# A change to a kernel

A Trainium2 kernel in Tile. Each change is traced through the code before it is run; then its result is given, and at the end why.

## The inputs

From the reference program:

~~~python
D_MODEL = 1024
BATCH = 1
SEQ = 512
DEPTH = 2
CHUNK = 64
Q_BLOCK = 128
D_MIX = D_MODEL
N_HEADS = 8
QK_NOPE = 64
QK_ROPE = 32
QK_DIM = QK_NOPE + QK_ROPE
V_DIM = 64
Q_LORA = 384
KV_LORA = 256
ATTN_W = N_HEADS * V_DIM
CONV_W = D_MIX - ATTN_W
CONV_K = 31
D_FF = 2816
ROPE_THETA = 10000.0
EPS = 1e-6
IN_COLS = Q_LORA + KV_LORA + QK_ROPE + 2 * CONV_W
kernel_name = "hymba_mla_conformer_conv_macaron"
_drawn_inputs = setup_inputs
def setup_inputs(seed: int = 0) -> dict:
    key = jax.random.key(seed)
    ks = jax.random.split(key, 24)
    L, D, F = DEPTH, D_MODEL, D_FF
    def w(k, shape, fan_in):
        return jax.random.normal(k, shape, jnp.float32) * (fan_in ** -0.5)
    def gain(k, shape):
        return 1.0 + 0.02 * jax.random.normal(k, shape, jnp.float32)
    def bias(k, shape):
        return 0.02 * jax.random.normal(k, shape, jnp.float32)
    return {
        "x": jax.random.normal(ks[0], (BATCH, SEQ, D), jnp.float32),
        "ffn1_norm": gain(ks[1], (L, D)),
        "ffn1_w_gate": w(ks[2], (L, D, F), D),
        "ffn1_w_up": w(ks[3], (L, D, F), D),
        "ffn1_w_down": w(ks[4], (L, F, D), F),
        "mix_norm": gain(ks[5], (L, D)),
        "w_in": w(ks[6], (L, D, IN_COLS), D),
        "q_latent_norm": gain(ks[7], (L, Q_LORA)),
        "w_uq": w(ks[8], (L, Q_LORA, N_HEADS * QK_DIM), Q_LORA),
        "kv_latent_norm": gain(ks[9], (L, KV_LORA)),
        "w_ukv": w(ks[10], (L, KV_LORA, N_HEADS * (QK_NOPE + V_DIM)), KV_LORA),
        "q_norm": gain(ks[11], (L, QK_DIM)),
        "k_norm": gain(ks[12], (L, QK_DIM)),
        "conv_w": w(ks[13], (L, CONV_K, CONV_W), CONV_K),
        "conv_b": bias(ks[14], (L, CONV_W)),
        "conv_ln_g": gain(ks[15], (L, CONV_W)),
        "conv_ln_b": bias(ks[16], (L, CONV_W)),
        "w_out": w(ks[17], (L, D_MIX, D), D_MIX),
        "ffn2_norm": gain(ks[18], (L, D)),
        "ffn2_w_gate": w(ks[19], (L, D, F), D),
        "ffn2_w_up": w(ks[20], (L, D, F), D),
        "ffn2_w_down": w(ks[21], (L, F, D), F),
        "post_norm": gain(ks[22], (L, D)),
    }
def setup_inputs(seed=0):
    import zlib
    import numpy as np
    out = dict(_drawn_inputs(seed))
    spreads = {}
    factors = {'ffn1_norm': 4.232,
     'mix_norm': 4.034,
     'q_latent_norm': 8.0,
     'kv_latent_norm': 8.0,
     'q_norm': 8.0,
     'k_norm': 8.0,
     'conv_ln_g': 4.113,
     'conv_ln_b': 4.689,
     'ffn2_norm': 5.259}
    for name, (base, spread) in spreads.items():
        noise = np.random.default_rng([zlib.crc32(name.encode()), seed]).standard_normal(out[name].shape)
        drawn = base * np.exp(spread * noise) if base else spread * noise
        out[name] = __import__('jax').numpy.asarray(drawn.astype(out[name].dtype))
    for name, factor in factors.items():
        out[name] = (out[name] * factor).astype(out[name].dtype)
    return out
~~~

## The kernel

This version passes the check below. Parts that the changes do not touch are left out, as marked.

~~~python
from contextlib import ExitStack, nullcontext
import concourse.bass as bass
import concourse.tile as tile
from concourse import mybir
from concourse._compat import with_exitstack
FP = mybir.dt.float32
FR = mybir.dt.float32r
BF = mybir.dt.bfloat16
I32 = mybir.dt.int32
AF = mybir.ActivationFunctionType
ALU = mybir.AluOpType
AX = mybir.AxisListType
P = 128
D = 1024
S = 512
L = 2
KD = D // P
NT = S // P
H = 8
DN = 64
DR = 32
DQ = DN + DR
DV = 64
QL = 384
KVL = 256
CW = 512
CK = 31
F = 2816
NF = F // P
EPS = 1e-6
WC = 1024
HS = S // 2
RING = 35
WIDE = 6
NP = 3
NC = 2
CHUNKS = ((0, 2), (2, 5), (5, 8), (8, 11))
CONV = "DAAD"
AHEAD = 2
PAUSE = 16
SEQ = "q0 R c1 q1 q2 qo k kt tt uq uk c2 c3"
POOLW = "wo"
QFOLD = 0
GLUP = 0
EARLY = "s"
PRELOAD = 1
E1 = 0
YP = 1
E2 = 2
E3 = 3
WOG = 3
WAKE = 10
KS = (0, 2, 4, 6, 1, 3, 5, 7)
WOP = 4
EVP = "DAD"
ORDER = "t0s1p3v4o5"
JOINED = ("b21", "t3", "t4")
VECS = [("g1", 8), ("gm", 8), ("g2", 8), ("gp", 8), ("gql", 3), ("gkl", 2),
        ("cw", 4 * CK), ("cb", 4), ("lg", 4), ("lb", 4), ("gq", 1), ("gk", 1)]
VOFF = {}
_o = 0
for _n, _w in VECS:
    VOFF[_n] = (_o, _w)
    _o += _w
VN = _o
CCOS, CSIN, CID = 0, 64, 128
CN = 256
@with_exitstack
def encoder_kernel(ctx: ExitStack, tc: tile.TileContext, xT, consts, vecs, rgain, wgu1, wd1, wdq1,
                   wcv, wql, wkl, wuq, wkv, wout, wgu2, wd2, wdq2, out):
    nc = tc.nc
    PSUM = bass.MemoryType.PSUM
    cpool = ctx.enter_context(tc.tile_pool(name="const", bufs=1))
    ring = ctx.enter_context(tc.tile_pool(name="ring", bufs=RING))
    tmps = ctx.enter_context(tc.tile_pool(name="tmps", bufs=5))
    wpool = ctx.enter_context(tc.tile_pool(name="w", bufs=4))
    small = ctx.enter_context(tc.tile_pool(name="small", bufs=2))
    psum = ctx.enter_context(tc.tile_pool(name="psum", bufs=7, space=PSUM))
    uid = [0]
    def nm(s):
        uid[0] += 1
        return f"{s}{uid[0]}"
    def slot(dt=FP, w=S):
        return ring.tile([P, w], dt, tag="r", name=nm("r"))
    def tmp(w=S, dt=FP):
        return tmps.tile([P, w], dt, tag="t", name=nm("t"))
    def bank():
        return psum.tile([P, S], FP, tag="ps", name=nm("ps"))
    def tiny(tag, w, dt=FP):
        return small.tile([P, w], dt, tag=tag, name=nm(tag))
    V, A, G, T = nc.vector, nc.scalar, nc.gpsimd, nc.tensor
    x = cpool.tile([P, KD, S], FP, name="x")
    cst = cpool.tile([P, CN], FP, name="cst")
    vec = cpool.tile([P, L, VN], FP, name="vec")
    rg = cpool.tile([P, L, 2, DR], FP, name="rg")
    first_gain = cpool.tile([P, KD], FP, name="first_gain")
    A.dma_start(out=first_gain, in_=vecs[:, 0, VOFF["g1"][0]:VOFF["g1"][0] + KD])
    nc.sync.dma_start(out=x[:, 0, :], in_=xT[0])
    ident = cst[:, CID:CID + P]
    ones = cpool.tile([P, P], FP, name="ones")
    V.memset(ones, 1.0)
    A.activation(tiny("pre", 1), ones[:, 0:1], AF.Silu)
    awake = bank()
    for _ in range(WAKE):
        T.matmul(awake[:, 0:P], ones, ones, start=True, stop=True)
    minus_half = cpool.tile([P, H], FP, name="minus_half")
    V.memset(minus_half, -0.5)
    onesm = cpool.tile([P, P], FP, name="onesm")
    V.memset(onesm, 1.0 / CW)
    mrow = cpool.tile([P, P], BF, name="mrow")
    V.memset(mrow, 0.0)
    V.memset(mrow[0:1, 0:64], 1.0)
    mneg = cpool.tile([P, 64], BF, name="mneg")
    V.memset(mneg, 0.0)
    V.memset(mneg[0:1, :], -1e30)
    def vv(l, name):
        o, w = VOFF[name]
        return vec[:, l, o:o + w]
    def load_w(src, w, kind=""):
        raw = wpool.tile([P, WC], FP, tag="raw", name=nm("raw"), bufs=3)
        nc.sync.dma_start(out=raw[:, :w], in_=src)
        hi = wpool.tile([P, WC], FR, tag="wh", name=nm("wh"))
        order["cast"] = A.copy(hi[:, :w], raw[:, :w]).ins
        lo = low()
        if kind == "sum":
            A.activation(lo[:, :w], raw[:, :w], AF.Copy, scale=-1.0)
            G.dma_start(out=lo[:, :w], in_=src, accum_op=ALU.add)
            return hi, lo
        (G if kind in POOLW.split() else V).tensor_tensor(lo[:, :w], raw[:, :w], hi[:, :w].bitcast(FP),
                                                          ALU.subtract)
        return hi, lo
    def low():
        return wpool.tile([P, WC], FR, tag="wl", name=nm("wl"))
    order = {}
    def mm3(o, lh, ll, rh, rl, first, last, free=False):
        T.matmul(o, lh, rh, start=first, stop=False, skip_group_check=free)
        T.matmul(o, lh, rl, start=False, stop=False, skip_group_check=free)
        order["mm"] = T.matmul(o, ll, rh, start=False, stop=last, skip_group_check=free).ins
        return order["mm"]
    def split(src, made=slot):
        hi, lo = made(FR), made(FR)
        order["high"] = A.copy(hi, src).ins
        order["evicted"] = V.tensor_tensor(lo, src, hi.bitcast(FP), ALU.subtract).ins
        return hi, lo
    def split_scaled(src, scale, w=S, p=P):
        hi, lo = slot(FR, w), slot(FR, w)
        order["split"] = A.activation(hi[:p], src, AF.Copy, scale=scale).ins
        V.scalar_tensor_tensor(lo[:p], src, scale, hi[:p].bitcast(FP), ALU.mult, ALU.subtract)
        return hi, lo
    def rsqrt(y, ve):
        return G.tensor_tensor(y, ve, minus_half[:, 0:y.shape[1]], ALU.pow).ins
    class Stats:
        def __init__(self):
            self.acc = self.tail = None
        def add(self, src, scale=1.0, last=False, eng=None, apart=False):
            if self.acc is None:
                self.acc = slot()
                A.activation(self.acc, src, AF.Square, scale=scale)
                return
            sq = tmp()
            A.activation(sq, src, AF.Square, scale=scale)
            if apart:
                self.tail = sq
                return
            (eng or (V if last else G)).tensor_tensor(self.acc, self.acc, sq, ALU.add)
        def sums(self):
            ps = bank()
            parts = [self.acc] + ([self.tail] if self.tail is not None else [])
            for part in parts:
                for t in range(NT):
                    order["sums"] = T.matmul(ps[:, t:t + 1], part[:, t * P:(t + 1) * P], ones[:, 0:1],
                                             start=part is self.acc and (t == 0 or len(parts) == 1),
                                             stop=part is parts[-1], skip_group_check=len(parts) > 1).ins
            return ps[:, 0:NT]
        def token(self, n):
            self.ve = small.tile([P, NT], FP, tag="vtok", name=nm("vtok"), bufs=4)
            V.tensor_scalar(self.ve, self.sums(), 1.0 / n, EPS, ALU.mult, ALU.add)
            r = small.tile([P, NT], FP, tag="rtok", name=nm("rtok"), bufs=4)
            rsqrt(r, self.ve)
            return r
    def spread(r):
        dg = tmp()
        V.tensor_tensor(dg.rearrange("p (t j) -> p t j", t=NT),
                        ident[:, None, :].to_broadcast([P, NT, P]),
                        r[:, :, None].to_broadcast([P, NT, P]), ALU.mult)
        ps = bank()
        order["spread"] = T.matmul(ps, ones, dg, start=True, stop=True).ins
        return ps
    def spread_sb(r):
        ps = spread(r)
        R = slot()
        A.copy(R, ps)
        return R
    def group(o, w, rhs, ks, n, ts=slice(0, S)):
        for k in ks:
            c = slice(k * P, (k + 1) * P)
            order["product"] = mm3(o, w[0][:, c], w[1][:, c], rhs[k][0][:, ts], rhs[k][1][:, ts], k == 0, k == n - 1)
    def groups(srcs, rhs, ws=None):
        ws = ws or [load_w(src, WC) for src in srcs]
        os = [bank() for _ in srcs]
        for ks in (range(KD - 1), range(KD - 1, KD)):
            for o, w in zip(os, ws):
                group(o, w, rhs, ks, KD)
        return os
    def split_into(q, src, w=WC):
        hi = wpool.tile([P, WC], FR, tag="wh", name=nm("wh"))
        A.copy(hi[:, :w], src[:, :w])
        lo = low()
        order["lo"] = V.tensor_tensor(lo[:, :w], src[:, :w], hi[:, :w].bitcast(FP), ALU.subtract).ins
        return hi, lo
    def ffn(l, gx, norm, wgu, wd, wdq, gain, done, w0=None, halved=KD):
        with tc.tile_pool(name="f", bufs=4) as fpool:
            ffn_body(fpool, l, gx, norm, wgu, wd, wdq, gain, done, w0, halved)
    def ffn_body(fpool, l, gx, norm, wgu, wd, wdq, gain, done, w0, halved):
        def quarter():
            return fpool.tile([P, WC], FP, tag="fr", name=nm("fr"), bufs=4)
        def late():
            return wpool.tile([P, WC], FP, tag="raw", name=nm("raw"), bufs=3)
        def wide(t):
            return t.rearrange("p (j t) -> p j t", j=2)
        def quarters(w, n, first=False):
            a = quarter(), quarter() if first else late(), quarter(), quarter()
            for q in range(4):
                nc.sync.dma_start(out=a[q][:, :n], in_=w[q])
            return *a, late()
        def plain(os, ws, ks):
            for gu, o in enumerate(os):
                for k in ks if o is not None else ():
                    w = ws[k % 2]
                    c = slice(gu * 512 + k // 2 * P, gu * 512 + (k // 2 + 1) * P)
                    mm3(o, w[0][:, c], w[1][:, c], gx[k][0], gx[k][1], k == 0, k == KD - 1)
        def plain_first(os, ws):
            for k in KS:
                for gu, o in enumerate(os):
                    w = ws[k % 2]
                    c = slice(gu * 512 + k // 2 * P, gu * 512 + (k // 2 + 1) * P)
                    mm3(o, w[0][:, c], w[1][:, c], gx[k][0], gx[k][1], k == KS[0], k == KS[-1])
        def plain_out(os, R):
            t = tmp()
            V.tensor_tensor(t, os[0], R, ALU.mult)
            s = tmp()
            A.activation(s, t, AF.Silu)
            u = tmp()
            V.tensor_tensor(u, os[1], R, ALU.mult)
            V.tensor_tensor(u, u, s, ALU.mult)
            return split(u)
        def after(name):
            return tc.issue_after(order[name]) if name in order else nullcontext()
        X = {n: [] for n in ("b11", "b21", "b22", "t1", "t2", "t3", "t4")}
        def operands(R):
            def joined(src):
                both = fpool.tile([P, 2, S], FR, tag="xj", name=nm("xj"), bufs=WIDE)
                A.copy(both[:, :, 0:HS], src)
                V.tensor_tensor(both[:, :, HS:S], src, both[:, :, 0:HS].bitcast(FP), ALU.subtract)
                return both
            def halved(src, own=False):
                hi, lo = (fpool.tile([P, S], FR, tag="xs", name=nm("xs"), bufs=2) if own else slot(FR)
                          for _ in range(2))
                h3, l3 = (v.rearrange("p (j t) -> p j t", j=2) for v in (hi, lo))
                A.copy(h3, src)
                V.tensor_tensor(l3, src, h3.bitcast(FP), ALU.subtract)
                return hi, lo
            def diff(a, b, op=ALU.subtract):
                t = tmp().rearrange("p (j t) -> p j t", j=2)
                V.tensor_tensor(t, a, b, op)
                return t
            for i in range(2):
                e, o = wide(quarter()), wide(quarter())
                for j in range(2):
                    for par, t in ((0, e), (1, o)):
                        m = 4 * i + 2 * j + par
                        V.scalar_tensor_tensor(t[:, j], x[:, m, :], gain[:, m:m + 1], R, ALU.mult, ALU.mult)
                        yield
                b11, b12, b21, b22 = (v[:, :, h * HS:(h + 1) * HS] for v in (e, o) for h in range(2))
                for n, src in (("b11", b11), ("b21", b21)):
                    X[n].append((joined if n in JOINED else halved)(src))
                    yield
                t3 = diff(b12, b22)
                yield
                t2 = diff(t3, b11)
                yield
                X["t2"].append((joined if "t2" in JOINED else halved)(t2))
                yield
                X["t3"].append((joined if "t3" in JOINED else halved)(t3))
                yield
                t1 = diff(b11, b12)
                yield
                X["t1"].append((joined if "t1" in JOINED else halved)(t1))
                yield
                t4 = diff(b21, t2, ALU.add)
                yield
                X["t4"].append((joined if "t4" in JOINED else halved)(t4))
                yield
                X["b22"].append(halved(b22, i == 1))
                yield
        def product(o, w, n, start, stop):
            with tc.issue_after(order["pe"]):
                for gu in range(2):
                    for k in range(4):
                        hi, lo = X[n][k // 2]
                        t = slice(k % 2 * HS, (k % 2 + 1) * HS)
                        c = slice(gu * 512 + k * P, gu * 512 + (k + 1) * P)
                        last = mm3(o[:, gu * HS:(gu + 1) * HS], w[0][:, c], w[1][:, c], hi[:, t], lo[:, t],
                                   start and gu == 0 and k == 0, stop and k == 3, True)
            order["pe"] = last
        def product_joined(os, w, n, start):
            with tc.issue_after(order["pe"]):
                for gu, o in enumerate(os):
                    for k in range(4):
                        both = X[n][k // 2][:, k % 2]
                        c = slice(gu * 512 + k * P, gu * 512 + (k + 1) * P)
                        T.matmul(o, w[0][:, c], both, start=start and k == 0, stop=False, skip_group_check=True)
                        last = T.matmul(o[:, 0:HS], w[1][:, c], both[:, 0:HS], start=False, stop=k == 3,
                                        skip_group_check=True).ins
            order["pe"] = last
        def parts(os):
            return [(slice(gu * HS, (gu + 1) * HS), o[:, 0:HS], o[:, HS:S]) for gu, o in enumerate(os)]
        def copied(o, src):
            A.copy(o, src)
            return o
        def subtracted(w, src, n=WC):
            lo = fpool.tile([P, WC], FR, tag="ls", name=nm("ls"), bufs=2)
            A.activation(lo[:, :n], src[:, :n], AF.Copy, scale=-1.0)
            G.dma_start(out=lo[:, :n], in_=w, accum_op=ALU.add)
            return lo
        def summed(w, src, n=WC, lo=None):
            lo = subtracted(w, src, n) if lo is None else lo
            hi = wpool.tile([P, WC], FR, tag="wh", name=nm("wh"))
            A.copy(hi[:, :n], src[:, :n])
            return hi, lo
        def pair(p, quartered):
            a11, a12, a21, a22, s3 = quarters(wgu[l, p], WC, p == CHUNKS[0][1])
            bx, by, bz = bank(), (bank(), bank()), (bank(), bank())
            product(bx, split_into("a11", a11), "b11", True, True)
            a = copied(tmp(), bx)
            product_joined(by, summed(wgu[l, p, 1], a12), "b21", True)
            with after("first"):
                V.tensor_tensor(s3, a11, a21, ALU.add)
                V.tensor_tensor(a21, a21, a22, ALU.add)
                V.tensor_tensor(a11, a11, a21, ALU.add)
                V.tensor_tensor(a12, a12, a11, ALU.add)
            s = tmp()
            for c, main, rest in parts(by):
                V.tensor_tensor(a[:, c], a[:, c], main, ALU.add)
                V.tensor_tensor(a[:, c], a[:, c], rest, ALU.add)
                if c.start == 0:
                    A.activation(s[:, 0:HS], a[:, 0:HS], AF.Silu)
            V.tensor_tensor(s[:, 0:HS], s[:, 0:HS], a[:, HS:S], ALU.mult)
            product(bx, split_into("s2", a11), "t2", False, True)
            r2 = wide(fpool.tile([P, WC], FP, tag="e", name=nm("e"), bufs=1))
            copied(r2[:, 0], bx)
            product_joined(bz, split_into("s3", s3), "t3", True)
            d = tmp()
            for c, main, rest in parts(bz):
                A.copy(d[:, c], main)
                V.tensor_tensor(d[:, c], d[:, c], rest, ALU.add)
            product(bx, split_into("s1", a21), "t1", False, True)
            copied(r2[:, 1], bx)
            order["first"] = V.tensor_tensor(r2[:, 1], d, r2[:, 1], ALU.subtract).ins
            product_joined(bz, summed(wgu[l, p, 3], a22), "t4", False)
            for c, main, rest in parts(bz):
                V.tensor_tensor(r2[:, 0, c], main, r2[:, 0, c], ALU.subtract)
                V.tensor_tensor(r2[:, 0, c], rest, r2[:, 0, c], ALU.add)
            s2 = tmp()
            s2v = s2.rearrange("p (h t) -> p h t", h=2)
            A.activation(s2v, r2[:, :, 0:HS], AF.Silu)
            V.tensor_tensor(s2v, s2v, r2[:, :, HS:S], ALU.mult)
            product(bx, split_into("s4", a12), "b22", False, True)
            A.activation(s[:, HS:S], bx[:, 0:HS], AF.Silu)
            V.tensor_tensor(s[:, HS:S], s[:, HS:S], bx[:, HS:S], ALU.mult)
            if not quartered:
                return [split(s), split(s2)]
            h0, h1 = slice(0, HS), slice(HS, S)
            b = slot(FR)
            A.copy(b[:, h0], s[:, h0])
            V.tensor_tensor(b[:, h1], s[:, h0], b[:, h0].bitcast(FP), ALU.subtract)
            b2 = split(s2)
            u, v = fpool.tile([P, S], FP, tag="u", name=nm("u"), bufs=1), tmp()
            V.tensor_tensor(u[:, h0], s[:, h1], s2[:, h1], ALU.subtract)
            order["u0"] = V.tensor_tensor(u[:, h1], u[:, h0], s[:, h0], ALU.subtract).ins
            V.tensor_tensor(v[:, h0], s[:, h0], s[:, h1], ALU.subtract)
            V.tensor_tensor(v[:, h1], s2[:, h0], u[:, h1], ALU.add)
            us = split(u)
            order["u"] = order["evicted"]
            vs = split(v)
            order["v"], order["vh"] = order["evicted"], order["high"]
            return [{"b11": (b[:, h0], b[:, h1]), "b21": [w[:, h0] for w in b2], "b22": [w[:, h1] for w in b2],
                     "t3": [w[:, h0] for w in us], "t2": [w[:, h1] for w in us],
                     "t1": [w[:, h0] for w in vs], "t4": [w[:, h1] for w in vs]}]
        def down(act, chunk):
            n = 2 * NP * P
            for g in range(2):
                a11, a12, a21, a22, s3 = quarters(wdq[l, g, chunk], n)
                px, py, pz = bank(), bank(), bank()
                def times(o, src, name, start, q=None, lo=None):
                    hi, lo = split_into(name, src, n) if q is None else summed(wdq[l, g, chunk, q], src, n, lo)
                    with tc.issue_after(order["pe"]):
                        for k in range(NP):
                            for i in range(2):
                                c = slice((i * NP + k) * P, (i * NP + k + 1) * P)
                                last = mm3(o[:, i * HS:(i + 1) * HS], hi[:, c], lo[:, c], *act[k][name],
                                           start and k == 0 and i == 0, k == NP - 1, True)
                    order["pe"] = last
                def add(row, h, o, sign):
                    v = x[:, 4 * g + 2 * (1 - row):4 * g + 2 * (1 - row) + 2, h * HS:(h + 1) * HS]
                    return V.scalar_tensor_tensor(v, o.rearrange("p (m t) -> p m t", m=2), 0.5 * sign, v, ALU.mult,
                                                  ALU.add).ins
                times(px, a11, "b11", True)
                with after("u0"):
                    add(0, 0, px, 1)
                times(py, a12, "b21", True, 1)
                with after("u"):
                    add(0, 0, py, 1)
                with after("first") if g else nullcontext():
                    V.tensor_tensor(s3[:, :n], a11[:, :n], a21[:, :n], ALU.add)
                with after("first"):
                    V.tensor_tensor(a21[:, :n], a21[:, :n], a22[:, :n], ALU.add)
                    V.tensor_tensor(a11[:, :n], a11[:, :n], a21[:, :n], ALU.add)
                times(px, a11, "t2", False)
                order["second"] = add(1, 0, px, -1)
                with after("second" if g == 0 else "first"):
                    V.tensor_tensor(a12[:, :n], a12[:, :n], a11[:, :n], ALU.add)
                lo = subtracted(wdq[l, g, chunk, 3], a22, n)
                with after("u"):
                    times(pz, s3, "t3", True)
                add(1, 1, pz, 1)
                with after("v"), after("vh"):
                    times(px, a21, "t1", False)
                    order["first"] = add(1, 1, px, -1)
                    times(pz, a22, "t4", False, 3, lo)
                    add(1, 0, pz, 1)
                with after("v"), after("vh"):
                    times(px, a12, "b22", False)
                add(0, 1, px, 1)
        steps = None
        def scaled(os, R):
            nonlocal steps
            steps = operands(R)
            for o in os:
                act.append(plain_out(o, R))
        def advance(n):
            for _ in range(n):
                next(steps, None)
        for p0, p1 in CHUNKS:
            f0, fn = 2 * p0, 2 * (p1 - p0)
            act = []
            last = p1 == NF // 2
            for p in range(p0, p1):
                if p == 0:
                    os = []
                    for r in range(2):
                        ws = w0[2 * r:2 * r + 2] if w0 else [load_w(wgu[l, p, 2 * r + q], WC) for q in range(2)]
                        os.append([bank(), bank()])
                        if w0 and not r:
                            plain_first(os[r], ws)
                        elif w0:
                            plain(os[r][:1], ws, range(KD))
                            plain([None] + os[r][1:], ws, range(KD // 2))
                            with tc.issue_after(order["mm"]):
                                norm()
                            with after("sums"):
                                plain([None] + os[r][1:], ws, range(KD // 2, KD))
                        else:
                            plain(os[r], ws, range(KD - 1))
                            plain(os[r], ws, range(KD - 1, KD))
                            if not w0:
                                R = norm()
                    if not w0:
                        scaled(os, R)
                elif p < CHUNKS[0][1]:
                    for r in range(2):
                        ws = [load_w(wgu[l, p, 2 * r + q], WC) for q in range(2)]
                        o = [bank(), bank()]
                        if w0 and not r:
                            with tc.issue_after(order["mm"]):
                                plain(o[:1], ws, KS[:KD // 4])
                            with tc.issue_after(order["mm"]):
                                R = norm()
                            with after("spread"):
                                plain(o[:1], ws, KS[KD // 4:])
                                plain([None] + o[1:], ws, range(KD))
                            scaled(os, R)
                        else:
                            plain(o, ws, range(KD))
                        advance(8)
                        act.append(plain_out(o, R))
                else:
                    order.setdefault("pe", order["mm"])
                    act += pair(p, p0 > 0 and not last)
            if p0 and not last:
                down(act, (p0 - CHUNKS[0][1]) // NP)
                continue
            ahead = {}
            if p0 == 0:
                for m in range(3):
                    ahead[m] = bank(), load_w(wd[l, m, :, f0 * P:(f0 + fn) * P], fn * P)
                    group(*ahead[m], act, range(fn - 1), fn)
            for m in range(halved if last else KD):
                if m in ahead:
                    pd, w = ahead[m]
                    group(pd, w, act, range(fn - 1, fn), fn)
                else:
                    pd = bank()
                    group(pd, load_w(wd[l, m, :, f0 * P:(f0 + fn) * P], fn * P), act, range(fn), fn)
                if p0 == 0:
                    advance(2)
                    if norm.after:
                        with tc.issue_after(order["evicted"]):
                            norm.after(m)
                order["evicted"] = V.scalar_tensor_tensor(x[:, m, :], pd, 0.5, x[:, m, :], ALU.mult, ALU.add).ins
                if last:
                    done(m)
            if last:
                ms = range(halved, KD)
                ws = [load_w(wd[l, m, :, f0 * P:(f0 + fn) * P], fn * P) for m in ms]
                for h in range(2):
                    ts = slice(h * HS, (h + 1) * HS)
                    for m, w in zip(ms, ws):
                        pd = bank()
                        group(pd[:, 0:HS], w, act, range(fn), fn, ts)
                        V.scalar_tensor_tensor(x[:, m, ts], pd[:, 0:HS], 0.5, x[:, m, ts], ALU.mult, ALU.add)
                        done(m, h)
            if p0 == 0:
                advance(99)
    def gained(l, name, gx, g=None):
        g = vv(l, name) if g is None else g
        def f(m):
            gx.append(split_scaled(x[:, m, :], g[:, m:m + 1]))
        return f
    def mix(l, gx, norm, done):
        with tc.tile_pool(name="k", bufs=4) as kpool:
            mix_body(kpool, l, gx, norm, done)
    def mix_body(kpool, l, gx, norm, done):
        u, order = [], {}
        def kept(dt=FP):
            return kpool.tile([P, S], dt, tag="m", name=nm("m"), bufs=2 * WIDE)
        ys = [None if kind == "D" else kpool.tile([P, S], FP, tag="y", name=nm("y"), bufs=2) for kind in CONV]
        def glu(pa, pg):
            tg = tmp()
            V.tensor_tensor(tg, pg, R, ALU.mult)
            sg = tmp()
            order["gate"] = A.activation(sg, tg, AF.Sigmoid).ins
            ta = tmp()
            V.tensor_tensor(ta, pa, R, ALU.mult)
            uc = kept()
            (G if GLUP else V).tensor_tensor(uc, ta, sg, ALU.mult)
            u.append(uc)
        def conv_in(c):
            pp = []
            for j in range(2):
                ps = bank()
                group(ps, load_w(wcv[l, 2 * c + j], WC, f"c{c}"), gx, range(KD), KD)
                pp.append(ps)
            glu(*pp)
        gql, gkl = vv(l, "gql"), vv(l, "gkl")
        KW = KVL + DR
        stq = Stats()
        cqT, ckT, pq, scqs, vs = [], [], [], [], []
        ssl, sspe = tiny("ssl", NT), tiny("sspe", NT)
        ckl = [slot().rearrange("p (t c) -> p t c", t=2) for _ in range(NT // 2)]
        cke = tiny("cke", NT * DR).rearrange("p (t d) -> p t d", t=NT)
        q = kpool.tile([P, NT, H, DQ], FP, tag="q", name=nm("q"), bufs=1)
        kn = kpool.tile([P, NT, H, DQ], FP, tag="kn", name=nm("kn"), bufs=1)
        cq, wkl_, sk, ckc, ratio = (tiny(n, NT) for n in ("cq", "wkl", "sk", "ckc", "ratio"))
        ssh = small.tile([P, NT, H], FP, tag="ssh", name=nm("ssh"))
        ssk = small.tile([P, NT, H], FP, tag="ssk", name=nm("ssk"))
        def latent_q(j):
            ps = bank()
            group(ps, load_w(wql[l, j], WC, "q"), gx, range(KD), KD)
            pq.append(ps)
        def latent_q_out():
            for j in range(3):
                cqT.append(split_scaled(pq[j], gql[:, j:j + 1]))
                stq.add(pq[j])
        def latent_k():
# ... lines 576 to 585 left out
            for t in range(NT):
                A.copy(ckl[t // 2][:, t % 2], pk[t][:, :KVL])
                A.copy(cke[:, t], pk[t][:, KVL:KW])
                j = tmp()
                A.activation(j[:, :KVL], pk[t][:, :KVL], AF.Square, accum_out=ssl[:, t:t + 1])
                j = tmp()
                A.activation(j[:, :DR], pk[t][:, KVL:KW], AF.Square, accum_out=sspe[:, t:t + 1])
        tabs = []
        for side in range(2):
            tb = small.tile([P, 4, NT, 16], FP, tag=f"tab{side}", name=nm("tab"), bufs=1)
# ... lines 596 to 600 left out
        def rope(v, tb, h):
# ... lines 602 to 604 left out
            w = nt * h * 16
            s1, s2 = tmp(), tmp()
            for i, src in enumerate((x1, x2, x1, x2)):
                a = (s1, s2)[i // 2][:, i % 2 * w:(i % 2 + 1) * w]
                a = a.rearrange("p (t h j) -> p t h j", t=nt, h=h)
                V.tensor_tensor(a, src, tb[:, i, :, None, :].to_broadcast([P, nt, h, 16]), ALU.mult)
                m.append(a)
            V.tensor_tensor(x1, m[0], m[1], ALU.subtract)
            V.tensor_tensor(x2, m[2], m[3], ALU.add)
        def turn_latent_k():
            for j in range(2):
                ps = bank()
                for t in range(NT):
                    T.transpose(ps[:, t * P:(t + 1) * P], ckl[t // 2][:, t % 2, j * P:(j + 1) * P], ident)
                ckT.append(split_scaled(ps, gkl[:, j:j + 1]))
            rope(cke[:, :, None, :], tabs[1], 1)
        def token_terms():
            vx = norm.st.ve
            V.tensor_scalar(cq, vx, EPS * EPS * DQ, None, ALU.mult)
            V.scalar_tensor_tensor(cq, stq.sums(), EPS * DQ / QL, cq, ALU.mult, ALU.add)
            V.tensor_scalar(wkl_, vx, EPS, None, ALU.mult)
            V.scalar_tensor_tensor(wkl_, ssl, 1.0 / KVL, wkl_, ALU.mult, ALU.add)
            rsqrt(sk, wkl_)
            V.tensor_tensor(ckc, rm, rm, ALU.mult)
            V.tensor_tensor(ckc, ckc, sspe, ALU.mult)
            V.scalar_tensor_tensor(ckc, ckc, EPS * DQ, wkl_, ALU.add, ALU.mult)
            V.tensor_tensor(ratio, rm, sk, ALU.mult)
            V.tensor_tensor(ratio, ratio, wkl_, ALU.mult)
        def queries():
            wq = [load_w(wuq[l, :, k * 768:(k + 1) * 768], 768, "uq") for k in range(3)]
            for t in range(NT):
                for hf in range(2):
                    hs = slice(hf * 4, hf * 4 + 4)
                    ps = bank()
                    for k in range(3):
                        ts_ = slice(t * P, (t + 1) * P)
                        cs = slice(hf * 384, (hf + 1) * 384)
                        mm3(ps[:, :384], cqT[k][0][:, ts_], cqT[k][1][:, ts_],
                            wq[k][0][:, cs], wq[k][1][:, cs], k == 0, k == 2)
                    A.copy(q[:, t, hs], ps[:, :384].rearrange("p (h d) -> p h d", h=4))
                    j = tmp()
                    A.activation(j[:, :384], ps[:, :384], AF.Square)
                    V.tensor_reduce(ssh[:, t, hs], j[:, :384].rearrange("p (h d) -> p h d", h=4),
                                    axis=AX.X, op=ALU.add)
                V.tensor_scalar(ssh[:, t], ssh[:, t], cq[:, t:t + 1], None, ALU.add)
                scq = small.tile([P, H], FP, tag="scq", name=nm("scq"), bufs=5)
# ... lines 651 to 658 left out
        def up_kv(w, t, n=S):
            ts_ = slice(t * P, (t + 1) * P)
            ps = bank()
            for k in range(2):
                cs = slice(k * n, (k + 1) * n)
                mm3(ps, ckT[k][0][:, ts_], ckT[k][1][:, ts_], w[0][:, cs], w[1][:, cs], k == 0, k == 1)
            return ps
        def keys():
            wk = load_w(wkv[l, 0], WC, "uk")
            for t in range(NT):
                ps = up_kv(wk, t)
                A.copy(kn[:, t, :, 0:DN], ps.rearrange("p (h d) -> p h d", h=H))
                j = tmp()
                A.activation(j, ps, AF.Square)
                V.tensor_reduce(ssk[:, t], j.rearrange("p (h d) -> p h d", h=H), axis=AX.X, op=ALU.add)
                V.tensor_scalar(ssk[:, t], ssk[:, t], ckc[:, t:t + 1], None, ALU.add)
                sck = small.tile([P, H], FP, tag="sck", name=nm("sck"))
                order["keys"] = rsqrt(sck, ssk[:, t])
                scp = small.tile([P, H], FP, tag="scp", name=nm("scp"))
# ... lines 678 to 680 left out
                V.tensor_tensor(kn[:, t, :, DN:DQ], cke[:, t, None, :].to_broadcast([P, H, DR]),
                                scp[:, :, None].to_broadcast([P, H, DR]), ALU.mult)
        first = groups([wcv[l, 0], wcv[l, 1]], gx)
        rm = norm()
        for step in SEQ.split():
            if step == "R":
                R = norm()
                glu(*first)
            elif step[0] == "c":
                conv_in(int(step[1]))
# ... lines 691 to 693 left out
        at = []
# ... lines 695 to 698 left out
        def turn(h):
            ps = bank()
            for t in range(NT):
                T.transpose(ps[0:DQ, t * P:(t + 1) * P], q[:, t, h], ident)
            qT = slot()
            A.activation(qT[0:DQ], ps[0:DQ], AF.Copy, scale=gqs[0:DQ])
            ps = bank()
            for t in range(NT):
                order["turned"] = T.transpose(ps[0:DQ, t * P:(t + 1) * P], kn[:, t, h], ident).ins
            kT = slot()
            V.tensor_scalar(kT[0:DQ], ps[0:DQ], gk, None, ALU.mult)
            heads[h]["qk"] = qT, kT
        def scores(h):
            qT, kT = heads[h]["qk"]
            b01, b2, b3 = bank(), bank(), bank()
            if h % 2 == 0:
                heads[h]["sums"] = small.tile([P, NT, 2], FP, tag="sums", name=nm("sums"), bufs=3)
            sums = heads[h - h % 2]["sums"]
            mx = small.tile([P, NT], FP, tag="mx", name=nm("mx"), bufs=3)
# ... lines 718 to 720 left out
            for i in range(NT):
                n = (i + 1) * P
                o = (b01[:, 0:128], b01[:, 128:384], b2[:, 0:384], b3)[i]
                T.matmul(o, qT[0:DQ, i * P:(i + 1) * P], kT[0:DQ, 0:n], start=True, stop=False)
                heads[h]["s"] = T.matmul(o[:, n - 64:n], mrow, mneg, start=False, stop=True).ins
                V.tensor_reduce(mx[:, i:i + 1], o, axis=AX.X, op=ALU.max, negate=True)
                p = ps[i]
# ... lines 728 to 733 left out
        def turn_p(h):
            pi = heads[h]["p"]
            pt = []
            for js, eng in (((0,), EVP[0]), ((1, 3), EVP[1]), ((2,), EVP[2])):
# ... lines 738 to 740 left out
                for j in js:
                    for i in range(j, NT):
                        heads[h]["t"] = T.transpose(ps[:, o:o + P], pi[i][:, j * P:(j + 1) * P], ident).ins
                        o += P
                    pt.append((j, sb[:, o - (NT - j) * P:o]))
                (A.copy if eng == "A" else V.tensor_copy)(sb[:, 0:o], ps[:, 0:o])
            heads[h]["pt"] = [p for _, p in sorted(pt, key=lambda e: e[0])]
        def values(h):
# ... lines 749 to 757 left out
            rs = small.tile([P, NT, 2], FP, tag="rs", name=nm("rs"))
            V.reciprocal(rs, heads[h - 1]["sums"])
            o = tmp()
            V.tensor_tensor(o.rearrange("p (t h d) -> p t h d", t=NT, h=2), po,
                            rs[:, :, :, None].to_broadcast([P, NT, 2, DV]), ALU.mult)
            heads[h]["o"] = o
        def turn_out(h):
            if h % 2 == 0:
                return
            o = heads[h]["o"]
            ps = bank()
            for t in range(NT):
                T.transpose(ps[:, t * P:(t + 1) * P], o[:, t * P:(t + 1) * P], ident)
            at.append(split(ps, kept if len(at) < 2 else slot))
        STAGES = [({"t": turn, "s": scores, "p": turn_p, "v": values, "o": turn_out}[c], int(d)) for c, d in zip(ORDER[::2], ORDER[1::2])]
# ... lines 773 to 793 left out
        for c in range(4):
            kind = CONV[c]
            acc = psum.tile([P, S], FP, tag="cv", name=nm("cv"), bufs=1) if kind == "D" else ys[c]
            tap = lambda k: cw[:, c * CK + k:c * CK + k + 1]
            A.activation(acc, u[c], AF.Identity, scale=tap(CK - 1), bias=cb[:, c:c + 1])
            for k in range(CK - 2, -1, -1):
# ... lines 800 to 803 left out
                pr = kpool.tile([P, S], FP, tag="pr", name=nm("pr"), bufs=3)
# ... lines 805 to 808 left out
                with tc.issue_after(order["keys"]) if s >= PAUSE or c > 1 else nullcontext():
                    order["conv"] = G.tensor_tensor(acc[:, s:], acc[:, s:], pr[:, s:], ALU.add).ins
            if kind == "D":
                A.copy(u[c], acc)
                ys[c] = u[c]
        early = []
        def early_groups(ms):
            with tc.issue_after(heads[H - 1][EARLY]):
                for m in ms:
                    early.append(bank())
                    group(early[m], wo[m], at, range(4), KD)
        early_groups(range(E1))
        ysum = tmp()
        G.tensor_tensor(ysum, ys[0], ys[1], ALU.add)
        G.tensor_tensor(ysum, ysum, ys[2], ALU.add)
# ... lines 824 to 830 left out
        for c in range(4):
            V.tensor_tensor(ys[c], ys[c], pm, ALU.subtract)
            st.add(ys[c], eng=V)
        r = st.token(CW)
# ... lines 835 to 839 left out
        for c in range(4):
            z = tmp()
            V.tensor_tensor(z, ys[c], pr, ALU.mult)
            s = tmp()
            A.activation(s, z, AF.Silu, bias=lb[:, c:c + 1], scale=lg[:, c:c + 1])
            cv.append(split(s))
        ac = at + cv
        for m0 in range(0, KD, WOG):
            ms = range(m0, min(m0 + WOG, KD))
            os = [bank() for _ in ms] if m0 else early
            for ks in (range(4), range(4, KD)) if m0 else (range(4, KD),):
                for m, o in zip(ms, os):
                    if m >= len(wo):
                        wo.append(load_w(wout[l, m], WC, "wo"))
                    group(o, wo[m], ac, ks, KD)
            for m, o in zip(ms, os):
                V.tensor_tensor(x[:, m, :], x[:, m, :], o, ALU.add)
                done(m)
    class Finish:
        def __init__(self, st, gp):
            self.st, self.gp, self.r = st, gp, []
            self.xg = [x[:, m, :] for m in range(KD)]
            self.ss, self.out = None, []
        def done(self, m, h=None):
            g = self.gp[:, m:m + 1]
            if h is None:
                self.st.add(x[:, m, :])
                A.activation(x[:, m, :], x[:, m, :], AF.Copy, scale=g)
                return
            ts = slice(h * HS, (h + 1) * HS)
            sq = tmp(HS)
            A.activation(sq, x[:, m, ts], AF.Square)
            if m < KD - 1:
# ... lines 873 to 875 left out
            if h == 0:
                self.ss = psum.tile([P, S], FP, tag="cv", name=nm("cv"), bufs=1)
                self.xg[m] = tmp()
            V.tensor_scalar(self.xg[m][:, ts], x[:, m, ts], g, None, ALU.mult)
            self.part(h, self.st.acc[:, ts], True)
# ... lines 881 to 889 left out
            self.r.append(r)
        def part(self, h, src, first):
            for t in range(2):
                i = T.matmul(self.ss[:, 2 * h + t:2 * h + t + 1], src[:, t * P:(t + 1) * P], ones[:, 0:1],
                             start=first and h == 0 and t == 0, stop=not first, skip_group_check=True)
            return i.ins
        def turn(self, t):
            turned = []
            for b in range(2):
                ps = bank()
                for i in range(4):
                    order["turn"] = T.transpose(ps[:, i * P:(i + 1) * P], self.xg[4 * b + i][:, t * P:(t + 1) * P],
                                                ident).ins
                turned.append(ps)
            self.out.append(turned)
        def __call__(self):
            opool = ctx.enter_context(tc.tile_pool(name="o", bufs=NT))
            with tc.issue_after(order["sums"]):
                for t in range(1, NT):
                    self.turn(t)
            for t in range(NT):
                r = self.r[t // 2][:, t % 2:t % 2 + 1]
                o = opool.tile([P, D], FP, tag="o", name=nm("o"))
                V.tensor_scalar(o[:, 0:S], self.out[t][0], r, None, ALU.mult)
                A.activation(o[:, S:D], self.out[t][1], AF.Copy, scale=r)
                nc.sync.dma_start(out=out[t * P:(t + 1) * P], in_=o)
# ... lines 916 to 919 left out
    w0 = [tuple(wpool.tile([P, WC], t, tag=tag, name=nm(tag), bufs=n)
                for t, tag, n in ((FP, "raw", 3), (FR, "wh", 4), (FR, "wl", 4))) for _ in range(2)]
    def half_w(q, gu):
        raw, hi, lo = (v[:, gu * 512:(gu + 1) * 512] for v in w0[q])
        nc.sync.dma_start(out=raw, in_=wgu1[0, 0, q, :, gu * 512:(gu + 1) * 512])
        A.copy(hi, raw)
        V.tensor_tensor(lo, raw, hi.bitcast(FP), ALU.subtract)
    for m in KS:
        if m:
# ... lines 929 to 941 left out
    def follow(l, name):
        nx, st = [], Stats()
        f = gained(l, name, nx)
        def done(m):
            f(m)
            st.add(x[:, m, :], last=m == KD - 1)
        return nx, st, done
    class Norm:
        def __init__(self, st):
            self.st, self.r, self.after = st, None, None
        def __call__(self):
            if self.r is None:
                self.r = self.st.token(D)
                return self.r
            return spread_sb(self.r)
    norm = Norm(st)
    for l in range(L):
# ... lines 959 to 967 left out
        if l + 1 < L:
# ... lines 969 to 971 left out
            def done2(m):
                nx.append(split_scaled(x[:, m, :], gc[:, m:m + 1]))
                st3.add(x[:, m, :], last=m == KD - 1)
                A.activation(x[:, m, :], x[:, m, :], AF.Copy, scale=gp[:, m:m + 1])
                st4.add(x[:, m, :], last=m == KD - 1)
            ffn(l, gx, norm2, wgu2, wd2, wdq2, vv(l, "g2"), done2)
            gx = nx
            class NormPost(Norm):
                def __call__(self):
                    if self.r is None:
# ... lines 982 to 987 left out
                        self.r = small.tile([P, NT], FP, tag="rtok", name=nm("rtok"), bufs=4)
# ... lines 989 to 991 left out
                    R = spread_sb(self.r)
                    Rp = spread_sb(self.rp)
                    def after(m):
                        V.tensor_tensor(x[:, m, :], x[:, m, :], Rp, ALU.mult)
# ... lines 996 to 1002 left out
def kernel(**inputs):
# ... lines 1004 to 1008 left out
    def cols(w):
        l, k, m = w.shape
        return w.reshape(l, k // P, P, m // P, P).transpose(0, 3, 2, 1, 4).reshape(l, m // P, P, k)
    def rows(w):
        l, k, m = w.shape
        return w.reshape(l, k // P, P, m).transpose(0, 2, 1, 3).reshape(l, P, k // P * m)
    def quarters(g, u):
        w = np.stack([g, u]).reshape(2, L, KD // 2, 2, P, NF // 2, 2, P)
        return w.transpose(1, 5, 6, 3, 4, 0, 2, 7).reshape(L, NF // 2, 4, P, WC)
    def down_quarters(w):
        n0, n1 = CHUNKS[0][1], CHUNKS[-1][0]
        w = w.reshape(L, NF // 2, 2, P, 2, 2, 2, P)[:, n0:n1, :, :, :, ::-1].reshape(L, NC, NP, 2, P, 2, 2, 2, P)
        return w.transpose(0, 5, 1, 6, 3, 4, 7, 2, 8).reshape(L, 2, NC, 4, P, 2 * NP * P)
    def feat(v):
        return v.reshape(L, -1, P).transpose(2, 0, 1)
# ... lines 1024 to 1031 left out
    def put(name, v, n=P):
        o, w = VOFF[name]
        vec[:n, :, o:o + w] = v
# ... lines 1035 to 1065 left out
    args = [nc.dram_tensor(k, v.shape, mybir.dt.from_np(v.dtype), kind="ExternalInput").ap()
            for k, v in arrays.items()]
    args.append(nc.dram_tensor("out_x", (S, D), FP, kind="ExternalOutput").ap())
# ... lines 1069 to 1073 left out
~~~

## The check

Each version is built for the chip and then run in the instruction-level simulator with its race detector on. The run must end, and the outputs must be finite and agree with the reference within bounds. A version can fail by a data race, a semaphore race, a deadlock, NaN or inf, wrong values, a read of memory that it has not written, or a refusal by the build. The simulator fills memory that was never written with NaN and refuses most reads of bytes that still belong to an earlier tile. Tile gives a tile its slot at its first write; tiles of one tag take their slots in the order in which the code first writes them, while other ready work may be reordered; a deadlock over slots is found when the kernel is built. The race detector takes semaphore waits and drains, with what follows from them, as order. Queue order serves between TensorE's matmuls and transposes, except in the row-tile case below; on another engine it does not order a compute instruction's write after an earlier compute instruction's read, whatever the distance. It also counts as data races, when nothing orders them, two engines on one PSUM bank and 32-partition quadrant, reads included; two matmuls from different row tiles of one tiling mode into one bank and quadrant; and two Pool instructions in which different Q7 cores both read or both write the same 16 partitions, the cores being counted from each operand's start partition. A wait on an engine's compute instruction covers its earlier compute instructions. Most reads of SBUF or PSUM bytes last written under another tensor's name are refused, padding included.

## Change 1, to the kernel above

~~~diff
--- before.py
+++ after.py
@@ -30,7 +30,7 @@
 EPS = 1e-6
 WC = 1024
 HS = S // 2
-RING = 35
+RING = 34
 WIDE = 6
 NP = 3
 NC = 2
@@ -72,7 +72,7 @@
     PSUM = bass.MemoryType.PSUM
     cpool = ctx.enter_context(tc.tile_pool(name="const", bufs=1))
     ring = ctx.enter_context(tc.tile_pool(name="ring", bufs=RING))
-    tmps = ctx.enter_context(tc.tile_pool(name="tmps", bufs=5))
+    tmps = ctx.enter_context(tc.tile_pool(name="tmps", bufs=6))
     wpool = ctx.enter_context(tc.tile_pool(name="w", bufs=4))
     small = ctx.enter_context(tc.tile_pool(name="small", bufs=2))
     psum = ctx.enter_context(tc.tile_pool(name="psum", bufs=7, space=PSUM))
@@ -350,13 +350,13 @@
             r2 = wide(fpool.tile([P, WC], FP, tag="e", name=nm("e"), bufs=1))
             copied(r2[:, 0], bx)
             product_joined(bz, split_into("s3", s3), "t3", True)
-            d = tmp()
-            for c, main, rest in parts(bz):
-                A.copy(d[:, c], main)
-                V.tensor_tensor(d[:, c], d[:, c], rest, ALU.add)
+            d = [copied(tmp(), o) for o in bz]
+            for t in d:
+                V.tensor_tensor(t[:, 0:HS], t[:, 0:HS], t[:, HS:S], ALU.add)
             product(bx, split_into("s1", a21), "t1", False, True)
             copied(r2[:, 1], bx)
-            order["first"] = V.tensor_tensor(r2[:, 1], d, r2[:, 1], ALU.subtract).ins
+            for t, (c, _, _) in zip(d, parts(bz)):
+                order["first"] = V.tensor_tensor(r2[:, 1, c], t[:, 0:HS], r2[:, 1, c], ALU.subtract).ins
             product_joined(bz, summed(wgu[l, p, 3], a22), "t4", False)
             for c, main, rest in parts(bz):
                 V.tensor_tensor(r2[:, 0, c], main, r2[:, 0, c], ALU.subtract)
~~~

### Trace

1. The hunks in the diff's order.
 - `RING = 35` becomes 34: pool `ring`, tag "r", tiles [128, 512] of 4 bytes, 2048 bytes per partition each.
 - `tmps` goes from `bufs=5` to `bufs=6`: tag "t", widest tile 2048 bytes.
 - In `pair`, `d` was one tmp holding both halves. It becomes two tmps, each a full copy of one `bz` bank, followed by an in-place VectorE add of columns 256:512 onto 0:256.
 - The subtraction into `r2[:, 1]` is split into two column halves, and `order["first"]` now names the second.

2. Space. The ring loses 2048 bytes per partition and tmps gains 2048. The sum is unchanged, so the build meets no new space demand.

3. Do the new `d` lines compute the old value? `product_joined` puts main sums in columns 0:256 and the correction product of the moving operand's low half in 256:512 of each bank. `parts` gives `main = o[:, 0:HS]` and `rest = o[:, HS:S]`. The old code formed main + rest in `d[:, c]`. The new one copies the whole bank, then adds `t[:, HS:S]` to `t[:, 0:HS]`, which gives the same sum. For gu = 0, `c` is 0:256 and for gu = 1 it is 256:512, so the two subtractions cover all 512 columns of `r2[:, 1]`. The values match.

4. Legality and written bytes. `copied(tmp(), o)` is `A.copy` of a [128, 512] fp32 bank into SBUF, and ScalarE may read PSUM. `product_joined` has written all 512 columns: the first matmul of each k spans `both` over [128, 512]. The add has two SBUF inputs starting at partition 0. The in-place output covers exactly the first input. `r2[:, 1]` is written by `copied(r2[:, 1], bx)` before both subtractions. Nothing is read unwritten.

5. Does a bank conflict arise on `bz`? The old code read `bz` with both ScalarE and VectorE. The new `d` lines read it with ScalarE alone, and the later product "t4" writes the same banks with `start=False`. Tile tracks the tile accesses and makes that matmul wait for the copies. The accumulation still continues on the same written bits, because a ScalarE read changes none, as the Trainium skill's PSUM page states for engines other than TensorE.

6. Can the tmps starve? In `pair`: `a` and `s` are live, then `d[0]` and `d[1]`, which makes four. The last read of `a` is `a[:, HS:S]` in the product with `s`, before `d`. Later come `s2` and, if quartered, `v`. The `d` tiles end at the subtraction that sets `order["first"]`, which depends on "t3" and "t1" and precedes `s2`. At most five of six are held, so the tmps close without trouble.

7. `order["first"]` moves to the second subtraction. It is used by `after("first")` for VectorE sums of the next pair and in `down`. The second subtraction follows on the same engine and depends only on earlier products, so no backward edge appears.

8. Now the ring: how many tags "r" are held at once in a middle chunk? First the operands. `JOINED = ("b21", "t3", "t4")` go to `fpool` tag "xj". The others, b11, t2, t1 and b22, use `halved`, which takes `slot(FR)` twice unless `own`. Trip i = 0: b11 2, t2 2, t1 2, b22 2, total 8. Trip i = 1: b11 2, t2 2, t1 2, while b22 is `halved(b22, i == 1)` and goes to tag "xs". That is 6. The sum is 14 ring slots.

9. How long do those 14 live? `CHUNKS` has pairs 2 to 4, 5 to 7 and 8 to 10 after the plain chunk. Every `pair` reads `X["b11"]`, `X["t2"]`, `X["t1"]` and `X["b22"]` for k // 2 = 0 and 1. So all 14 stay held until pair 10, long after the down step of chunk (2, 5).

10. What does a quartered pair take? The call is `pair(p, p0 > 0 and not last)`, true for (2, 5) and (5, 8). It makes `b = slot(FR)`, 1; `b2 = split(s2)`, 2; `us = split(u)`, 2; `vs = split(v)`, 2. `u` itself is in `fpool` and `v` in tmps. That is 7 per pair.

11. Run chunk (2, 5). Chunk 0's `act` of 4 pairs of tiles, 8 slots, is freed by its own down groups; `gx` (16 slots) and R end with chunk 0 and the last operand step. Pair 2 brings 14 + 7 = 21, pair 3 makes 28, pair 4 makes 35. The passing constant is 35, exactly this count. With 34, pair 4 has 14 + 14 + 7 - 1 = 34 after the hi tile of `vs`, and the lo tile of `vs` finds no slot.

12. Could an `act` tile be released before that lo tile is written? Readers of `act` are only in `down`. In `down` with g = 0, `times(px, a11, "b11", True)` reads `act[k]["b11"]` for k = 0, 1, 2, and that needs no `vs`. But the same tiles are read again with g = 1, so their release comes after g = 1's products. Could g = 1's products run first? `times` wraps its matmuls in `tc.issue_after(order["pe"])` and then sets `order["pe"] = last`, so each product follows the previous one on TensorE. Between them stands g = 0's `times(px, a21, "t1", False)`, which for k = 2 reads `vs` hi and lo of pair 4. The products of g = 1 therefore wait for the tile that is waiting for a slot.

13. Could an X tile be freed instead? Its last readers are in pairs 8 to 10, also chained by `order["pe"]` behind the downs. So no slot comes free. The cycle is: lo of `vs` waits for a release, the release waits for g = 1 or pair 10, and these wait for the "t1" product that reads lo of `vs`. The six tmps slots cannot serve tag "r", which is another pool.

14. Does reordering rescue it? Tiles of one tag are first written in code order, so the 35th slot stays behind the others. Any leftover tile such as `Stats.acc` would only add to the demand. Parts of `done` and `__call__` are left out, but they cannot lower the count of 35 from printed lines.

15. Weighing. The arithmetic of `d`, the banks and the tmps close. The ring is short by one slot at the third pair of chunk (2, 5) on every schedule, in the first `ffn`. The forecast is a slot deadlock found when the kernel is built.

Verdict before the run: it deadlocks (chance of passing: 3 in 100).

### Result

The version deadlocked.

~~~text
DeadlockException: Deadlock detected!
Tile tab2369_13382 (needed by I-13383, InstTensorTensor from kernel.py::597) is waiting for a slot of tag 'tab0' of pool 'small' (bufs=1); all of that tag's slots are held by tab647_3862.
Tile tab2370_13387 (needed by I-13388, InstTensorTensor from kernel.py::597) is waiting for a slot of tag 'tab1' of pool 'small' (bufs=1); all of that tag's slots are held by tab648_3867.
Tile r267_1447 (needed by I-1449, InstTensorTensor from kernel.py::143) is waiting for a slot of tag 'r' of pool 'ring' (bufs=34); all of that tag's slots are held by r116_586, r117_587, r125_621, r126_622, r137_670, r138_671, r181_945, r182_948, r183_949, r186_958, r187_959, r188_962, r189_963, r220_1187, r221_1190, r222_1191, r225_1200, r226_1201, r227_1204, r228_1205, r259_1429, r260_1432, r261_1433, r264_1442, r265_1443, r266_1446, r69_408, r70_409, r87_492, r88_493, r91_501, r92_502, r95_510, r96_511.
Tile fr312_1808 (needed by I-1812, InstDMACopy from kernel.py::224) is waiting for a slot of tag 'fr' of pool 'f' (bufs=4); all of that tag's slots are held by fr270_1452, fr290_1629, fr292_1631, fr293_1632.
Tile wh301_1667 (needed by I-1668, InstTensorCopy from kernel.py::329) is waiting for a slot of tag 'wh' of pool 'w' (bufs=4); all of that tag's slots are held by wh285_1562, wh287_1585, wh288_1606, wh298_1641.
Tile ls304_1715 (needed by I-1716, InstActivation from kernel.py::323) is waiting for a slot of tag 'ls' of pool 'f' (bufs=2); all of that tag's slots are held by ls282_1536, ls300_1664.
If the tiles on a line above must be live at the same time, raise bufs= for their tag or give some of them another tag.
  line 1069, in kernel: with tile.TileContext(nc, schedule_with_timeline_sim=True) as tc:
~~~

## Trying a fix

Steps 8 to 13 found this fault: r267_1447 is the lo tile of `vs`, and the 34 names listed for tag 'r' are 14 operands plus 20 quartered act tiles. Ring needs its 35th slot back; returning the one taken for tmps keeps the space total.

~~~diff
--- before.py
+++ after.py
@@ -31,5 +31,5 @@
 WC = 1024
 HS = S // 2
-RING = 34
+RING = 35
 WIDE = 6
 NP = 3
@@ -73,5 +73,5 @@
     cpool = ctx.enter_context(tc.tile_pool(name="const", bufs=1))
     ring = ctx.enter_context(tc.tile_pool(name="ring", bufs=RING))
-    tmps = ctx.enter_context(tc.tile_pool(name="tmps", bufs=6))
+    tmps = ctx.enter_context(tc.tile_pool(name="tmps", bufs=5))
     wpool = ctx.enter_context(tc.tile_pool(name="w", bufs=4))
     small = ctx.enter_context(tc.tile_pool(name="small", bufs=2))
~~~

With 35 slots the third quartered pair holds 14 + 21 tiles, all of which fit. The two-tile `d` stays. Its risk moves to tmps at 5: `a`, `s`, two `d` tiles and `s2` fit together, and `a` and `d` have ended their reads before `v` needs them. Both pool sizes and the space total are those of the passing kernel, so left-out phases meet their old counts. The waits for 'tab0', 'fr', 'wh' and 'ls' should follow from the ring. Chance of passing: 93 in 100.

The patched version passed the check.

The pass confirms that the slot returned to tag "r" ends the deadlock, and that two `d` tiles work with five tmps slots. The patch cures the fault but gives up the change's move of a slot from ring to tmps. Whether the space total forbids 35 together with six tmps was not tested, nor was the patched version run on a chip. One pair's `b` could likely come from tmps instead, untested.

## Why change 1 failed

The rule is slot accounting: a tag needs as many slots as tiles that must be live together, and a release helps only if it can happen without the tile that waits. It comes from Tile's first-write order for tiles of one tag and from the chain through `order["pe"]`. Before the change `RING = 35` met the peak exactly, with no slot to spare.

On a chip. The build stops while the instructions are being ordered, so no program exists and nothing reaches a chip.

The trace in hindsight. The forecast was right, and steps 8 to 13 decided it.

Step 6 is false in "`a` and `s` are live, then `d[0]` and `d[1]`, which makes four". By the code, and by the step's own next sentence, `a` is last read before `d` is made, so the required set there is `s`, `d[0]` and `d[1]`, three.

Step 14 mentions left-out parts, but its count rests on printed lines. The pass of the patched version settles under this check the doubts about the new `d` lines, the `bz` banks, the tmps and `order["first"]`.

To carry over. When a change takes one slot from a shared pool tag, count the tiles that must be live together at the peak (here long-lived operands plus three pairs' outputs), and check whether every release lies behind a product that needs the tile still waiting.
